# A change to a kernel

A Trainium2 kernel in Tile. Each change is traced through the code before it is run; then its result is given, and at the end why.

## The inputs

From the reference program:

~~~python
D_MODEL = 1024
BATCH = 1
SEQ = 512
DEPTH = 1
CHUNK = 64
D_MLSTM = D_MODEL // 2
D_POOL = D_MODEL - D_MLSTM
N_HEADS = 4
HEAD_DIM = D_MLSTM // N_HEADS
CONV_WIDTH = 4
POOL_WINDOWS = (2, 4, 8, 16)
N_POOL_GROUPS = len(POOL_WINDOWS)
POOL_GROUP_DIM = D_POOL // N_POOL_GROUPS
N_EXPERT_GROUPS = 4
EXPERTS_PER_GROUP = 8
N_EXPERTS = N_EXPERT_GROUPS * EXPERTS_PER_GROUP
TOP_K = 2
D_EXPERT = D_MODEL // 2
MOE_BLOCK = 128
EPS = 1e-6
COL_U = 0
COL_V = COL_U + D_MLSTM
COL_O = COL_V + D_MLSTM
COL_I = COL_O + D_MLSTM
COL_F = COL_I + N_HEADS
COL_P = COL_F + N_HEADS
IN_COLS = COL_P + D_POOL
DEPTH_2 = 2
N_A = DEPTH_2 // 2
N_B = DEPTH_2 - N_A
CHUNK_2 = 128
D_GATE = D_MODEL
N_GROUPS = 8
GROUP_DIM = D_GATE // N_GROUPS
N_HEADS_2 = 8
HEAD_DIM_2 = 64
V_DIM = 2 * HEAD_DIM_2
QK_WIDTH = N_HEADS_2 * 2 * HEAD_DIM_2
V_WIDTH = N_HEADS_2 * V_DIM
Q_BLOCK = 128
D_FF = int(math.ceil(8 * D_MODEL / 3 / 256) * 256)
_drawn_inputs = setup_inputs
def setup_inputs(seed=0):
    out = dict(first_inputs(seed))
    for name, value in second_inputs(seed + 1).items():
        if name != "x":
            out[name + "_2"] = value
    return out
def setup_inputs(seed=0):
    import zlib
    import numpy as np
    out = dict(_drawn_inputs(seed))
    spreads = {}
    factors = {'b_igate': 200.0,
     'b_router_group': 3.08,
     'b_router_expert': 2.745,
     'b_norm_2': 3.422,
     'b_lambda_2': 5.873,
     'b_subln_2': 3.441}
    for name, (base, spread) in spreads.items():
        noise = np.random.default_rng([zlib.crc32(name.encode()), seed]).standard_normal(out[name].shape)
        drawn = base * np.exp(spread * noise) if base else spread * noise
        out[name] = jnp.asarray(drawn.astype(out[name].dtype))
    for name, factor in factors.items():
        out[name] = (out[name] * factor).astype(out[name].dtype)
    return out
~~~

## The kernel

This version passes the check below. Parts that the changes do not touch are left out, as marked.

~~~python
import math
from contextlib import ExitStack
import numpy as np
import concourse.bass as bass
import concourse.bacc as bacc
import concourse.tile as tile
from concourse import mybir
from concourse.bass_utils import run_bass_kernel_spmd
F32 = mybir.dt.float32
F32R = mybir.dt.float32r
I32 = mybir.dt.int32
AF = mybir.ActivationFunctionType
OP = mybir.AluOpType
AX = mybir.AxisListType
S = 512
D = 1024
NT = 4
DT = 8
NH = 4
NE = 32
FF = 2816
EPS = 1e-6
LAM0 = 0.8 - 0.6 * math.exp(-0.3 * 1)
NEG = -1.0e30
BIG = 1 << 20
FSL = (12, 10)
NOVER = 8
def _chunks(w, kts, c0, n=512):
    return np.concatenate([w[k * 128:(k + 1) * 128, c0:c0 + n] for k in kts], axis=1)
def _col(v):
    return np.ascontiguousarray(np.reshape(v, (-1, 128)).T)
COLS = {}
# ... lines 33 to 39 left out
NCOL = _n
SMALL = {}
# ... lines 42 to 45 left out
NSMALL = _n
# ... lines 47 to 74 left out
COFF, CARR = _consts()
def _row_consts():
    pair = np.arange(96, dtype=np.float32)
    thr = 128.0 * (1 + np.arange(96) // 32)
    return np.concatenate([pair, thr, np.arange(1, NOVER + 1)]).astype(np.float32)[None, :]
def layout(a):
    w2, w1 = [], []
    ada = a["ada_w"][0]
    names = []
    def add2(name, arr):
        names.append(("w2", len(w2), name))
        w2.append(arr)
    def add1(name, arr):
        names.append(("w1", len(w1), name))
        w1.append(arr)
# ... lines 90 to 100 left out
    def full(name, w, groups):
        for g in range(groups):
            for h in range(2):
                add2(f"{name}{g}_{h}", _chunks(w, range(4 * h, 4 * h + 4), 512 * g))
# ... lines 105 to 157 left out
class Stream:
    PAIRS = (("w0", "w1"), ("w2", "w3"), ("t0", "t1"), ("t2", "t3"))
    def __init__(self, K, order):
        self.K, self.order = K, order
        self.loaded = self.split = self.next = self.free = 0
        self.raw, self.pair, self.turn, self.rturn = {}, {}, 0, 0
        self.done = set()
        self.ahead, self.npair = 0, 2
        self.stop = self.hold = len(order)
    def fill(self):
        while self.free in self.done:
            self.done.remove(self.free)
            self.free += 1
        while self.loaded < self.stop:
            i = self.loaded
            ap, n, kind, nraw, gain = self.order[i]
            if i >= self.free + nraw:
                break
            self.rturn %= nraw
            t = self.K.sb(f"r{self.rturn}", [128, 2048])
            self.rturn += 1
            self.K.nc.sync.dma_start(t[:, :n], ap)
            self.raw[i] = t
            self.loaded += 1
    def _split(self, i):
        ap, n, kind, _, gain = self.order[i]
        K = self.K
# ... lines 185 to 201 left out
    def get(self):
        i = self.next
        self.next += 1
        self.run(i)
        return self.pair.pop(i)
    def run(self, i=-1):
        while self.split < len(self.order):
            j, kind = self.split, self.order[self.split][2]
            if j > i and (j >= self.loaded or j >= self.hold or len(self.pair) > (self.ahead if kind == "expert" else min(self.ahead, 1)) - (i < 0)):
                break
            self._split(j)
            self.split += 1
            self.fill()
        self.fill()
class Kern:
    def __init__(self, ctx, tc, ap, where):
        self.tc, self.nc, self.ap, self.where = tc, tc.nc, ap, where
        self.pool = ctx.enter_context(tc.tile_pool(name="sb", bufs=1))
        self.pp = ctx.enter_context(tc.tile_pool(name="ps", bufs=1, space=bass.MemoryType.PSUM))
        self.dr = ctx.enter_context(tc.tile_pool(name="dr", bufs=1, space=bass.MemoryType.DRAM))
        ctx.enter_context(tc.manual_schedule())
        self.uid = 0
        self.half = 0
        self.bg, self.ada_w = [], []
        self.sq = {}
    def sb(self, tag, shape, dtype=F32, bufs=1):
        self.uid += 1
        return self.pool.tile(shape, dtype, name=f"{tag}_{self.uid}", tag=tag, bufs=bufs)
    def ps(self, i):
        self.uid += 1
        return self.pp.tile([128, 2, 512], F32, name=f"p{i}_{self.uid}", tag=f"p{i}", bufs=1)
    def bank(self, i):
        self.uid += 1
        return self.pp.tile([128, 512], F32, name=f"q{i}_{self.uid}", tag=f"q{i}", bufs=1)
    def banks4(self, i=None):
        if i is None:
            i = self.half
        self.half = 1 - i
        if i == 0:
            a, b = self.ps(0), self.ps(1)
            return [a[:, 0], a[:, 1], b[:, 0], b[:, 1]]
        a = self.ps(2)
        return [a[:, 0], a[:, 1], self.bank(0), self.bank(1)]
    def mm(self, out, l, r, start, stop):
        self.nc.tensor.matmul(out, lhsT=l, rhs=r, start=start, stop=stop)
    def mm3(self, out, l, r, start, stop):
        (lh, ll), (rh, rl) = l, r
        self.mm(out, lh, rh, start, False)
        self.mm(out, lh, rl, False, False)
        self.mm(out, ll, rh, False, stop)
    def act(self, out, in_, f=AF.Copy, **kw):
        return self.nc.scalar.activation(out, in_, f, **kw)
    def tt(self, out, a, b, op):
        return self.nc.vector.tensor_tensor(out=out, in0=a, in1=b, op=op)
    def ts(self, out, a, s1, s2=None, op0=OP.mult, op1=None):
        if s2 is None:
            return self.nc.vector.tensor_scalar(out, a, s1, None, op0=op0)
        return self.nc.vector.tensor_scalar(out, a, s1, s2, op0=op0, op1=op1)
    def stt(self, out, a, s, b, op0, op1, **kw):
        return self.nc.vector.scalar_tensor_tensor(out, a, s, b, op0=op0, op1=op1, **kw)
    def tpairs(self):
        r = []
        for i in range(4):
            t = self.sb(f"t{i}", [128, 2, 2, S], F32R)
            r += [(t[:, 0, 0], t[:, 0, 1]), (t[:, 1, 0], t[:, 1, 1])]
        return r
    def slot(self, i, shape, dtype=F32):
        return self.sb(f"a{i}", shape, dtype)
    def bc(self, ap, o, n):
        return bass.AP(tensor=ap.tensor, offset=ap.offset + o, ap=[[0, 128], [1, n]])
    def const(self, name):
        o, n = COFF[name]
        return self.cst[:, o:o + n]
    def col(self, name, i=0, n=1):
        o = COLS[name] + i
        return self.cols[:, o:o + n]
    def small_w(self, name, o, n):
        o += SMALL[name]
        return self.small[:, o:o + n]
    def rsqrt(self, s, n, tag):
        y = self.sb(tag + "y", [128, n])
        t = self.sb(tag + "t", [128, n])
        ti = t.bitcast(I32)
        self.nc.vector.tensor_scalar(ti, s.bitcast(I32), 1, None, op0=OP.logical_shift_right)
        self.nc.vector.tensor_scalar(y.bitcast(I32), ti, -1.0, 1597463007.0, op0=OP.mult, op1=OP.add)
        for _ in range(3):
            self.tt(t, y, y, OP.mult)
            self.stt(t, t, -0.5, s, OP.mult, OP.mult)
            self.stt(y, t, 1.5, y, OP.add, OP.mult)
        return y
    def bcast_cols(self, out, cols, n):
        for i in range(n):
            self.nc.tensor.transpose(out[:, i * 128:(i + 1) * 128], cols[:, i:i + 1].to_broadcast([128, 128]),
                                     self.const("ident"))
    def stats_add(self, x, dt, tag="sqacc", scale=1.0):
        if dt == 0:
            self.sq[tag] = self.sb(tag, [128, S])
            self.act(self.sq[tag], x, AF.Square, scale=scale)
        else:
            t = self.sb("sqt", [128, S], bufs=2)
            self.act(t, x, AF.Square, scale=scale)
            self.tt(self.sq[tag], self.sq[tag], t, OP.add)
    def sums(self, out, tag="sqacc"):
        for t in range(NT):
            self.mm(out[:, t:t + 1], self.sq[tag][:, t * 128:(t + 1) * 128], self.const("ones")[:, :1], True, True)
    def rstd(self, bank, tag="sqacc"):
        self.sums(bank, tag)
        ms = self.sb("ms", [128, NT])
        self.ts(ms, bank[:, :NT], 1.0 / D, EPS, OP.mult, OP.add)
        return self.rsqrt(ms, NT, "rs")
    def spread(self, bank, y):
        self.bcast_cols(bank, y, NT)
        r = self.sb("rstdB", [128, S])
        self.act(r, bank)
        return r
    def stats_done(self, bank, rcol=None):
        y = self.rstd(bank)
        if rcol is not None:
            self.nc.vector.tensor_copy(rcol, y)
        return self.spread(bank, y)
    def factor(self, f, at=(10, 22), rcol=None):
        def steps():
            for _ in range(at[0]):
                yield
            y = self.rstd(self.bank(0))
            if rcol is not None:
                self.nc.vector.tensor_copy(rcol, y)
            for _ in range(at[0], at[1]):
                yield
            f["r"] = self.spread(self.bank(0), y)
        self.bg.append(steps())
    def split_scaled(self, hi, lo, x, g):
        self.act(hi, x, AF.Copy, scale=g)
        self.stt(lo, x, g, hi, OP.mult, OP.subtract)
    def split(self, hi, lo, x):
        self.act(hi, x)
        self.tt(lo, x, hi, OP.subtract)
    def step(self):
        for g in list(self.bg):
            try:
                next(g)
            except StopIteration:
                self.bg.remove(g)
    def drain(self):
        while self.bg:
            self.step()
    def group(self, specs, acts, banks, weights_stationary=True, start=True, stop=True):
        for ci, kts in enumerate(specs):
            wh, wl = self.ws.get()
            units = [(i, o) for i in range(len(kts)) for o in range(4)]
            if ci == len(specs) - 1 and stop:
                units = [(i, o) for o in range(4) for i in range(len(kts))]
            for i, o in units:
                kt = kts[i]
                st = start and ci == 0 and i == 0
                sp = stop and ci == len(specs) - 1 and i == len(kts) - 1
                if weights_stationary:
                    c = slice(i * 512 + o * 128, i * 512 + o * 128 + 128)
                    self.mm3(banks[o], (wh[:, c], wl[:, c]), acts[kt], st, sp)
                else:
                    c, r = slice(o * 128, o * 128 + 128), slice(i * 512, i * 512 + 512)
                    self.mm3(banks[o], (acts[kt][0][:, c], acts[kt][1][:, c]), (wh[:, r], wl[:, r]), st, sp)
                self.step()
    def order(self):
        o = []
        def w(name, nraw=4, gain=None):
            k, i = self.where[name]
            o.append((self.ap[k][i], 2048 if k == "w2" else 1024, "split", nraw, gain))
# ... lines 370 to 387 left out
        def full(name, gs, gain=None):
            for g in gs:
                for h in range(2):
                    w(f"{name}{g}_{h}", 2, None if gain is None else (gain, 4 * h))
        def ffn(l):
            f0 = 0
            for s, n in enumerate(FSL):
                for q in range(f0 // 2, (f0 + n) // 2):
                    for h in range(2):
                        w(f"gu{l}_{q}_{h}", 2)
                for g in range(2):
                    for k0 in range(0, n, 4):
                        w(f"dn{l}_{s}_{g}_{k0}", 2)
                f0 += n
# ... lines 402 to 418 left out
        self.xT = self.sb("xT", [128, DT, S])
        for q in range(4):
            nc.sync.dma_start(self.xT[:, 2 * q:2 * q + 2].rearrange("p a t -> p (a t)"), ap["x"][:, q * 1024:(q + 1) * 1024])
        self.ws = Stream(self, self.order())
        self.ada_n = [0, 0]
        self.ada_t = [self.sb(f"r{2 + i}", [128, 2, D]) for i in range(2)]
        self.ada_fill(2)
        self.ws.stop = 1
        self.ws.fill()
        self.ada_fill()
        self.ws.stop = self.ws.hold = self.wide
# ... lines 430 to 440 left out
    def ada_buf(self, k):
        return self.ada_t[k % 4 // 2][:, k % 2]
    def ada_fill(self, most=48):
        done, k = self.ada_n
        while k < min(most, 48, done + 4):
            self.nc.sync.dma_start(self.ada_buf(k), self.ap["w_ada"][k])
            k += 1
        self.ada_n[1] = k
    def load_late(self):
        self.nc.sync.dma_start(self.cst[:, 256:], self.ap["consts"][:, 256:])
        self.nc.sync.dma_start(self.small, self.ap["small"])
    def tmp(self):
        return self.sb("ht", [128, S], bufs=2)
    def mixer(self):
        nc = self.nc
        xT = self.xT
# ... lines 457 to 464 left out
        def scales(j):
            self.modulation(self.mod[:, j:j + 1])
            self.modulation(self.mod[:, 8 + j:9 + j])
            m = self.mod[:, j:j + 9:8]
            self.tt(m, m, self.cols[:, COLS["ada_b"] + j:COLS["ada_b"] + j + 9:8], OP.add)
            self.stt(A1[:, j:j + 1], self.mod[:, j:j + 1], 1.0, self.col("norm1_g", j), OP.add, OP.mult)
# ... lines 471 to 475 left out
        for j in range(DT):
            if j < 2:
                self.tt(xr[j], xT[:, j], rB, OP.mult)
            else:
                nc.gpsimd.tensor_tensor(out=xr[j], in0=xT[:, j], in1=rB, op=OP.mult)
        hl = self.tpairs()
        banks = self.banks4(0) + self.banks4(1)
        def operand(j):
            kw = dict(scale=A1[:, j:j + 1], bias=self.mod[:, 8 + j:9 + j])
            t = self.tmp()
            self.act(hl[j][0], xr[j], AF.Identity, **kw)
            self.act(t, xr[j], AF.Identity, **kw)
            return t
        w = self.ws.get()
        t = operand(0)
        self.tt(hl[0][1], t, hl[0][0], OP.subtract)
        scales(1)
        t = operand(1)
        for j in range(DT):
            wh, wl = w
            if j < 6:
                scales(j + 2)
            if j < 7:
                w = self.ws.get()
                self.tt(hl[j + 1][1], t, hl[j + 1][0], OP.subtract)
            if j < 6:
                t = operand(j + 2)
            if j == 3:
                self.load_late()
            if j == 7:
                self.ws.ahead = 1
                self.ws.run()
            for o in (4, 5, 6, 7, 0, 1, 2, 3):
                c = slice(o * 128, o * 128 + 128) if o < 4 else slice(512, 548) if o == 4 else slice(548 + (o - 5) * 128, 676 + (o - 5) * 128)
                out = banks[o][:36] if o == 4 else banks[o]
                self.mm3(out, (wh[:, c], wl[:, c]), hl[j], j == 0, j == 7)
        gs = self.sb("gs", [36, S])
        self.act(gs, banks[4][:36])
        pr = [self.slot(10 + i, [128, 2, S]) for i in range(2)]
        praw, pw = [pr[0][:, 0], pr[0][:, 1], pr[1][:, 0]], pr[1][:, 1]
        for g in range(3):
            self.act(praw[g], banks[5 + g])
        vtt = [self.slot(4 + i, [128, 2, 2, 257]) for i in range(2)]
        vT = [vtt[t // 2][:, t % 2] for t in range(NT)]
        for t in vtt:
            nc.vector.memset(t[:, :, :, 128:129], 1.0)
        uct = [self.slot(i, [128, 2, S]) for i in range(2)]
        uc = [uct[h // 2][:, h % 2] for h in range(NH)]
        plt = [self.slot(2 + i, [128, 2, S]) for i in range(2)]
        pooled = [plt[g // 2][:, g % 2] for g in range(4)]
        ct = {}
        def tap(o):
            ct[o] = self.tmp()
            self.act(ct[o], banks[o], AF.Identity, scale=self.col("conv_w", 12 + o), bias=self.col("conv_b", o))
        def taps(o):
            t = ct[o]
            for k in (2, 1, 0):
                d = 3 - k
                self.stt(t[:, d:], banks[o][:, :S - d], self.col("conv_w", 4 * k + o), t[:, d:], OP.mult, OP.add)
        def silu(o):
            self.act(uc[o], ct[o], AF.Silu)
        def pool(g, raw):
            P = nc.gpsimd
            src = raw
            for k in range(g + 1):
                dst = pw if (g - k) % 2 == 0 else pooled[g]
                d = 1 << k
                P.tensor_tensor(out=dst[:, d:], in0=src[:, d:], in1=src[:, :S - d], op=OP.add)
                P.tensor_copy(dst[:, :d], src[:, :d])
                src = dst
            ic = COFF["invc"][0] + 16 * g
            out = pooled[g]
            P.tensor_scalar(out[:, 16:], src[:, 16:], 1.0 / (2 << g), None, op0=OP.mult)
            P.tensor_tensor(out=out[:, :16], in0=src[:, :16], in1=self.cst[:, ic:ic + 16], op=OP.mult)
            P.tensor_tensor(out=out, in0=out, in1=raw, op=OP.subtract)
        def side():
            g = self.gate_rows(gs)
            tap(0)
            next(g)
            taps(0)
            tap(1)
            next(g)
            taps(1)
            next(g)
            silu(0)
            silu(1)
            tap(2)
            tap(3)
            for _ in g:
                pass
            for _ in range(17):
                yield
            taps(2)
            taps(3)
            silu(2)
            silu(3)
            for g in range(3):
                pool(g, praw[g])
        self.bg.append(side())
        vb = self.banks4(1)
        self.group(self.HALVES, hl, vb, weights_stationary=False)
        for t in range(NT):
            v = vb[t].rearrange("p (a b e) -> p a b e", a=2, b=2)
            for i in range(2):
                self.act(vT[t][:, :, 129 * i:129 * i + 128], v[:, :, i])
        wh, wl = self.ws.get()
        p3 = self.ps(0)[:, 0]
        for k in range(8):
            c = slice(k * 128, k * 128 + 128)
            self.mm3(p3, (wh[:, c], wl[:, c]), hl[k], k == 0, k == 7)
        self.act(praw[0], p3)
        pool(3, praw[0])
        self.gate_cols()
        qk = []
        for h in range(NH):
            b = self.ps((h + 1) % 2)
            self.mm(b[:, 0], self.small_w("w_q", h * 128, 128), uc[h], True, True)
            self.mm(b[:, 1], self.small_w("w_k", h * 128, 128), uc[h], True, True)
            t = self.slot(6 + h, [128, 2, S])
            self.act(t[:, 0], b[:, 0], AF.Copy, scale=128.0 ** -0.5)
            self.act(t[:, 1], b[:, 1])
            qk.append((t[:, 0], t[:, 1]))
        bp = self.sb("bp", [128, 4])
        self.tt(bp, self.col("b_pool", 0, 4), self.col("pool_scale", 0, 4), OP.mult)
        def pool_out(g):
            b = self.ps(g % 2)[:, 0]
            self.mm(b, self.small_w("w_pool", g * 128, 128), pooled[g], True, True)
            self.act(pooled[g], b, AF.Identity, scale=self.col("pool_scale", g), bias=bp[:, g:g + 1])
        for g in range(3):
            pool_out(g)
        ada = self.ada(16, 48)
        yl = [None] * 8
        so = []
        self.pooled_done = False
        self.bg.append(self.mlstm(qk, vT, uc, so, yl, ada))
        ob = self.banks4(0)
        self.group(self.HALVES, hl, ob)
        sot = self.slot(10, [128, 2, S])
        so += [sot[:, 0], sot[:, 1], self.small_w("w_q", 0, S), self.small_w("w_k", 0, S)]
        for o in range(4):
            self.act(so[o], ob[o], AF.Sigmoid)
        for i in (2, 3):
            t = self.sb(f"t{i}", [128, 2, 2, S], F32R)
            yl[2 * i], yl[2 * i + 1] = (t[:, 0, 0], t[:, 0, 1]), (t[:, 1, 0], t[:, 1, 1])
        pool_out(3)
        for g in range(4):
            self.split(*yl[4 + g], pooled[g])
            self.step()
        self.pooled_done = True
        for g in range(2):
            bk = self.banks4(0)
            self.group(([4, 5, 6, 7],), yl, bk)
            for o in range(4):
                d = 4 * g + o
                self.stt(xT[:, d], bk[o], self.mod[:, 16 + d:17 + d], xT[:, d], OP.mult, OP.add)
        self.drain()
        self.G2 = self.sb("G2", [128, 8])
        self.stt(self.G2, self.mod[:, 24:32], 1.0, self.col("norm2_g", 0, 8), OP.add, OP.mult)
        self.h2t = [self.slot(i, [128, 2, S]) for i in range(4)]
        h2 = [self.h2t[dt // 2][:, dt % 2] for dt in range(DT)]
        def logits(dt):
            self.mm(self.lT[:36], self.small_w("w_r", dt * 36, 36), h2[dt], dt == 0, dt == 7)
        def shift():
            while self.ada_n[0] < 40:
                next(ada)
                yield
            self.lT = self.ps(0)[:, 0]
            sb = self.ps(1)
            for dt in range(DT):
                self.mm(sb[:, 0, :36], self.mod[:, 32 + dt:33 + dt].to_broadcast([128, 128]), self.small_w("w_r", dt * 36, 36), dt == 0, dt == 7)
            self.tt(self.rbias, self.rbias, sb[:, 0, :36], OP.add)
            yield
            shb = self.ps(1)
            for dt in range(DT):
                nc.tensor.transpose(shb[:, dt // 4, (dt % 4) * 128:(dt % 4) * 128 + 128], self.mod[:, 32 + dt:33 + dt].to_broadcast([128, 128]),
                                    self.const("ident"))
            self.shift = self.slot(8, [128, D])
            self.act(self.shift, shb.rearrange("p a b -> p (a b)"))
            yield
            for dt in range(4):
                logits(dt)
                yield
        for g in range(2):
            bk = self.banks4(g)
            if g == 1:
                self.bg.append(shift())
            self.group(([0, 1, 2, 3],), yl, bk)
            self.drain()
            for o in range(4):
                d = 4 * g + o
                self.stt(xT[:, d], bk[o], self.mod[:, 16 + d:17 + d], xT[:, d], OP.mult, OP.add)
                self.act(h2[d], xT[:, d], AF.Copy, scale=self.G2[:, d:d + 1])
                self.stats_add(xT[:, d], d)
                if g == 1:
                    logits(d)
        self.ada_gf = ada
        self.ws.ahead, self.ws.npair = 3, 4
    def modulation(self, out):
        t = self.ada_buf(self.ada_n[0])
        self.stt(t, t, 1.0, self.crow, OP.mult, OP.mult, accum_out=out)
        self.ada_n[0] += 1
        self.ada_fill()
    def ada(self, c0, c1):
        for c in range(c0, c1):
            self.modulation(self.mod[:, c:c + 1])
            if c % 8 == 7:
                m = self.mod[:, c - 7:c + 1]
                self.tt(m, m, self.col("ada_b", c - 7, 8), OP.add)
            yield
    def gate_rows(self, gs):
        nc = self.nc
        t = self.sb("E", [4, 2, S], bufs=2)
        fg, a = t[:, 0], t[:, 1]
        b, c = self.sb("W", [4, S], bufs=2), self.sb("W", [4, S], bufs=2)
        ig = gs[0:4]
        self.ts(ig, ig, self.gb[:, 0:1], None, OP.add)
        self.act(a, gs[32:36])
        self.ts(fg, a, self.gb[:, 1:2], None, OP.add)
        self.act(a, fg, AF.Abs)
        self.act(a, a, AF.Exp, scale=-1.0)
        yield
        self.ts(b, a, 1.0, None, OP.add)
        self.act(c, b, AF.Ln)
        yield
        self.stt(a, b, -1.0, a, OP.add, OP.subtract)
        self.act(b, c, AF.Exp, scale=-1.0)
        yield
        self.tt(a, a, b, OP.mult)
# ... lines 704 to 712 left out
        self.tt(fg, b, a, OP.subtract)
        self.td = self.sb("totd", [4, NH, NT])
        self.tt(self.td, self.const("ident")[:4, :4].unsqueeze(2).to_broadcast([4, NH, NT]),
                b[:, 127::128].unsqueeze(1).to_broadcast([4, NH, NT]), OP.mult)
    def gate_cols(self):
        nc = self.nc
        tr = self.bank(1)
        for t in range(NT):
            s = slice(t * 128, t * 128 + 128)
            nc.tensor.transpose(tr[:, 4 * t:4 * t + 4], self.gi[:, s], self.const("ident")[:4, :4])
            nc.tensor.transpose(tr[:, 16 + 4 * t:20 + 4 * t], self.gm[:, s], self.const("ident")[:4, :4])
        self.mm(tr[:, 32:48], self.const("ones")[:4, :], self.td.rearrange("p h c -> p (h c)"), True, True)
        g = self.sb("gcols", [128, 48])
        self.act(g, tr[:, :48])
        self.colx = self.sb("colx", [128, NT, NT, NH])
        tot = g[:, 32:48].rearrange("p (h c) -> p c h", h=NH)
        for j in range(NT):
            nc.vector.tensor_copy(self.colx[:, j, j], g[:, 4 * j:4 * j + 4])
            for c in range(j + 1, NT):
                self.tt(self.colx[:, j, c], self.colx[:, j, c - 1], tot[:, c - 1], OP.add)
        self.em = self.sb("em", [128, 16])
        self.act(self.em, g[:, 16:32], AF.Exp, scale=-1.0)
    def mlstm(self, qk, vT, uc, so, yl, ada):
        nc = self.nc
        num = [None] * NH
        Pa, Pb = self.slot(11, [128, 2, S]), self.sb("gs", [128, 256])
        P = [Pa[:, 0], Pa[:, 1, :384], Pb, Pa[:, 1, 384:]]
        sq = self.sb("msq", [128, NH, NT])
        dn = self.sb("mdn", [128, NH, NT])
        scl = self.sb("mscl", [128, NH, NT])
        def scores(h, j, bm):
            n = S - 128 * j
            sp = self.bank((j + 1) % 2)
            self.mm(sp[:, :n], qk[h][1][:, j * 128:(j + 1) * 128], qk[h][0][:, j * 128:], True, True)
            W = self.sb("W", [128, S], bufs=2)
            self.stt(W[:, :128], bm[:, j * 128:(j + 1) * 128], self.colx[:, j, j, h:h + 1], self.const("mneg"), OP.add, OP.add)
            self.act(W[:, :128], W[:, :128], AF.Exp)
            for c in range(j + 1, NT):
                self.act(W[:, (c - j) * 128:(c - j + 1) * 128], bm[:, c * 128:(c + 1) * 128], AF.Exp,
                         bias=self.colx[:, j, c, h:h + 1])
            self.tt(P[j], sp[:, :n], W[:, :n], OP.mult)
        def values(h, t, pv):
            a, i = h // 2, h % 2
            for j in range(t + 1):
                self.mm(pv[:, t // 2, (t % 2) * 256:(t % 2) * 256 + 129], P[j][:, (t - j) * 128:(t - j + 1) * 128],
                        vT[j][:, a, 128 * i:128 * i + 129], j == 0, j == t)
        def moments(h, pv):
            i = h % 2
            v = pv.rearrange("p a (b e) -> p a b e", b=2)
            num[h] = self.slot(6 + h, [128, NT, 128])
            self.act(num[h].rearrange("p (a b) e -> p a b e", a=2), v[:, :, :, i:i + 128])
            nc.vector.tensor_copy(dn[:, h].rearrange("p (a b) -> p a b", a=2), v[:, :, :, 128 * (1 - i)])
            for t in range(NT):
                junk = self.sb("sqt", [128, S], bufs=2)
                self.act(junk[:, :128], num[h][:, t], AF.Square, accum_out=sq[:, h, t:t + 1])
        def scales(h0):
            s = slice(h0, h0 + 2)
            f = lambda x: x[:, s].rearrange("p h t -> p (h t)")
            r, t = self.sb("mr", [128, 2, NT]), self.sb("mt", [128, 2, NT])
            self.stt(r, dn[:, s], -1.0, dn[:, s], OP.mult, OP.max)
            self.tt(r, r, self.em.rearrange("p (t h) -> p h t", h=NH)[:, s], OP.max)
            nc.vector.reciprocal(r, r)
            self.stt(t, sq[:, s], 1.0 / 128, r, OP.mult, OP.mult)
            self.tt(t, t, r, OP.mult)
            self.ts(t, t, EPS, None, OP.add)
            y = self.rsqrt(t.rearrange("p h t -> p (h t)"), 8, "mrs")
            self.tt(scl[:, s], y.rearrange("p (h t) -> p h t", h=2), r, OP.mult)
        def output(h):
            if h == 0:
                for i in range(2):
                    t = self.sb(f"t{i}", [128, 2, 2, S], F32R)
                    yl[2 * i], yl[2 * i + 1] = (t[:, 0, 0], t[:, 0, 1]), (t[:, 1, 0], t[:, 1, 1])
            for t in range(NT):
                self.act(num[h][:, t], num[h][:, t], AF.Copy, scale=scl[:, h, t:t + 1])
            b = self.bank(h % 2)
            for t in range(NT):
                nc.tensor.transpose(b[:, t * 128:(t + 1) * 128], num[h][:, t], self.const("ident"))
            t1 = self.tmp()
            nc.gpsimd.tensor_scalar(uc[h], uc[h], self.col("mlstm_skip", h), None, op0=OP.mult)
            self.stt(t1, b, self.col("mlstm_norm_g", h), uc[h], OP.mult, OP.add)
            self.tt(t1, t1, so[h], OP.mult)
            self.split(*yl[h], t1)
        for h in range(NH):
            bm0 = self.bank(0)
            self.mm(bm0, self.const("ident")[:4, h:h + 1].to_broadcast([4, 128]), self.bm, True, True)
            bm = self.sb("sqt", [128, S], bufs=2)
            self.act(bm, bm0)
            yield
            for j in range(NT):
                scores(h, j, bm)
                yield
            if h == 2:
                scales(0)
            next(ada)
            yield
            next(ada)
            yield
            pv = self.ps(2)
            for t in range(NT):
                values(h, t, pv)
                if t > 0:
                    next(ada)
                    yield
            moments(h, pv)
            yield
        scales(2)
        yield
        for h in range(NH):
            while not self.pooled_done:
                yield
            output(h)
            next(ada)
            yield
    def route(self):
        nc = self.nc
        h2 = [self.h2t[dt // 2][:, dt % 2] for dt in range(DT)]
        rs = self.rstd(self.bank(0))
        lT = self.sb("gs", [36, S])
        self.act(lT, self.lT[:36])
        lb = self.bank(1)
        for t in range(NT):
            nc.tensor.transpose(lb[:, t * 36:t * 36 + 36], lT[:, t * 128:(t + 1) * 128], self.const("ident")[:36, :36])
        self.h2d = self.dr.tile([S, D], F32, name="h2d")
        for t in range(NT):
            bk = self.ps((1, 2, 0)[t % 3])
            for dt in range(DT):
                nc.tensor.transpose(bk[:, dt // 4, (dt % 4) * 128:(dt % 4) * 128 + 128], h2[dt][:, t * 128:(t + 1) * 128],
                                    self.const("ident"))
            ht = self.slot(4 + t, [128, D])
            self.act(ht, bk.rearrange("p a b -> p (a b)"), AF.Copy, scale=rs[:, t:t + 1])
            nc.gpsimd.tensor_tensor(out=ht, in0=ht, in1=self.shift, op=OP.add)
            nc.sync.dma_start(self.h2d[t * 128:(t + 1) * 128], ht)
        self.xg = [self.slot(i, [128, D]) for i in range(3)]
        for x in self.xg:
            nc.gpsimd.memset(x, 0.0)
        L = self.sb("L", [128, NT, 36])
        self.tt(L, lb[:, :144].rearrange("p (t e) -> p t e", t=NT), rs.unsqueeze(2).to_broadcast([128, NT, 36]), OP.mult)
        self.tt(L, L, self.rbias.unsqueeze(1).to_broadcast([128, NT, 36]), OP.add)
        def first_max(v, n, w, tag):
            m = self.sb(tag + "m", [128, NT])
            nc.vector.tensor_reduce(m, v, AX.X, OP.max)
            oh = self.sb(tag + "o", [128, NT, n])
            self.tt(oh, v, m.unsqueeze(2).to_broadcast([128, NT, n]), OP.is_equal)
            self.tt(oh, oh, w.unsqueeze(1).to_broadcast([128, NT, n]), OP.mult)
            f = self.sb(tag + "f", [128, NT])
            nc.vector.tensor_reduce(f, oh, AX.X, OP.max)
            self.tt(oh, oh, f.unsqueeze(2).to_broadcast([128, NT, n]), OP.is_equal)
            return oh, m
# ... lines 861 to 869 left out
        A = self.slot(10, [128, 3, NT, 4, 8])
# ... lines 871 to 874 left out
        rk = self.bank(0)
        self.mm(rk[:, :128], self.const("lower"), Af[:, 2].rearrange("p t e -> p (t e)"), True, False)
        for u in range(3):
            self.mm(rk[:, u * 32 + 32:128], self.const("ones"), Af[:, 2, u].unsqueeze(1).to_broadcast([128, 3 - u, 32]), False, u == 2)
        pay = self.slot(11, [128, 2, NT, 32])
        po = COFF["pay"][0]
# ... lines 881 to 887 left out
        def table(blk):
            rb = rank
            if blk > 0:
                rb = self.sb("rankb", [128, 2, NT])
                self.ts(rb, rank, -128.0 * blk, None, OP.add)
            oh = self.slot(9, [128, 8, 128])
            self.tt(oh, self.const("slots").unsqueeze(1).to_broadcast([128, 8, 128]),
                    rb.rearrange("p k t -> p (k t)").unsqueeze(2).to_broadcast([128, 8, 128]), OP.is_equal)
            for i in range(8):
                self.mm(tab[:, blk * 32:blk * 32 + 32], oh[:, i], pay[:, i // NT, i % NT], i == 0, i == 7)
        def indices(w0, w1):
            n = w1 - w0
            T, z = self.sb(f"T{w0}", [128, n]), self.sb(f"Tz{w0}", [128, n])
            self.ts(z, tab[:, w0:w1], 0.0, float(BIG), OP.is_equal, OP.mult)
            self.stt(T, tab[:, w0:w1], -1.0, z, OP.add, OP.add)
            gidx, sidx = self.sb(f"gidx{w0}", [128, n], I32), self.sb(f"sidx{w0}", [128, n], I32)
            self.ts(z, T, 512.0, -512.0, OP.is_ge, OP.mult)
            self.tt(gidx, T, z, OP.add)
            nc.vector.tensor_copy(sidx, T)
            return gidx, sidx
        table(0)
        self.gidx, self.sidx = indices(0, 32)
        def later():
# ... lines 911 to 926 left out
            for t in range(NT):
                self.mm(tab[:, 128:160], self.const("ones"), Af[:, 2, t], t == 0, t == NT - 1)
            cnt = self.sb("cnt", [1, 32])
            self.act(cnt, tab[0:1, 128:160])
# ... lines 931 to 945 left out
            nc.vector.tensor_reduce(pr, lst, AX.X, OP.add)
            self.ts(ex, pr, 32.0, -32.0, OP.is_ge, OP.mult)
            self.tt(ex, ex, pr, OP.add)
            w = self.sb("exw", [1, NOVER])
            self.ts(w, pr, 64.0, -32.0, OP.is_ge, OP.mult)
            self.tt(ex, ex, w, OP.add)
            self.over = self.sb("overi", [1, 1 + 2 * NOVER], I32)
            nc.vector.tensor_copy(self.over, novf)
        self.route_later = later
    def gather(self, e):
        self.nc.gpsimd.indirect_dma_start(out=self.xg[e % 3], out_offset=None, in_=self.h2d[:, :],
                                          in_offset=bass.IndirectOffsetOnAxis(ap=self.gidx[:, e:e + 1], axis=0),
                                          bounds_check=S - 1, oob_is_err=False)
    def scatter(self, y, idx):
        self.nc.gpsimd.indirect_dma_start(out=self.y2[:, :], out_offset=bass.IndirectOffsetOnAxis(ap=idx, axis=0),
                                          in_=y, in_offset=None, bounds_check=2 * S - 1, oob_is_err=False)
    def experts(self):
        nc = self.nc
        self.y2 = self.dr.tile([2 * S, D], F32, name="y2")
        for e in range(2):
            self.gather(e)
        for _ in self.ada_gf:
            pass
        self.ws.stop = self.ws.hold = len(self.ws.order)
        self.ws.run()
        XT, ACT = {}, {}
        def x_t(e):
            b = self.ps(1)
            x = self.xg[e % 3]
            for k in range(8):
                nc.tensor.transpose(b[:, k // 4, (k % 4) * 128:(k % 4) * 128 + 128], x[:, k * 128:(k + 1) * 128], self.const("ident"))
            th = self.slot(3 + 2 * (e % 2), [128, D], F32R)
            tl = self.slot(4 + 2 * (e % 2), [128, D], F32R)
            f = b.rearrange("p a b -> p (a b)")
            self.act(th, f)
            self.tt(tl, f, th, OP.subtract)
            XT[e] = (th, tl)
        def gu(e, h, banks):
            th, tl = XT[e]
            for g in range(2):
                wh, wl = self.ws.get()
                for i in range(4):
                    k = 4 * h + i
                    c, r = slice(k * 128, k * 128 + 128), slice(i * 512, i * 512 + 512)
                    self.mm3(banks[:, g], (th[:, c], tl[:, c]), (wh[:, r], wl[:, r]), k == 0, k == 7)
        def act_t(e):
            b = self.bank(0)
            a = ACT[e]
            for k in range(4):
                nc.tensor.transpose(b[:, k * 128:k * 128 + 128], a[:, k * 128:(k + 1) * 128], self.const("ident"))
            t = self.slot(7 + e % 2, [128, 2, 512], F32R)
            self.act(t[:, 0], b)
            self.tt(t[:, 1], b, t[:, 0], OP.subtract)
            ACT[e] = t
        def down(e):
            t = ACT.pop(e)
            b = self.ps(2)
            for g in range(2):
                wh, wl = self.ws.get()
                for k in range(4):
                    c, r = slice(k * 128, k * 128 + 128), slice(k * 512, k * 512 + 512)
                    self.mm3(b[:, g], (t[:, 0, c], t[:, 1, c]), (wh[:, r], wl[:, r]), k == 0, k == 3)
            yo = self.slot(9 + e % 2, [128, D])
            self.act(yo, b.rearrange("p a b -> p (a b)"))
            self.scatter(yo, self.sidx[:, e:e + 1])
        x_t(0)
        self.route_later()
        for e in range(NE + 1):
            if e < NE:
                banks = self.ps(0)
                gu(e, 0, banks)
            if e > 0:
# ... lines 1018 to 1030 left out
    def overflow(self):
        nc, tc = self.nc, self.tc
        _, (n,) = nc.values_load_multi_w_load_instructions(self.over[0:1, 0:1], min_val=0, max_val=NOVER)
        with tc.For_i(0, n, 1) as i:
# ... lines 1035 to 1045 left out
            nc.gpsimd.indirect_dma_start(out=x, out_offset=None, in_=self.h2d[:, :],
                                         in_offset=bass.IndirectOffsetOnAxis(ap=gi[:, 0:1], axis=0),
                                         bounds_check=S - 1, oob_is_err=False)
            b = self.ps(1)
            for k in range(8):
                nc.tensor.transpose(b[:, k // 4, (k % 4) * 128:(k % 4) * 128 + 128], x[:, k * 128:(k + 1) * 128], self.const("ident"))
            xt = self.slot(1, [128, D])
            self.act(xt, b.rearrange("p a b -> p (a b)"))
            def weights(c):
                w = self.sb(f"t{c % 2}", [128, 2048])
                nc.sync.dma_start(w, self.ap["we"][bass.ds(e * 6 + c, 1)].rearrange("o p c -> (o p) c"))
                return w
            gub = self.ps(0)
            for c in range(4):
                w = weights(c)
                for k in range(4):
                    kk = 4 * (c // 2) + k
                    self.mm(gub[:, c % 2], xt[:, kk * 128:kk * 128 + 128], w[:, k * 512:(k + 1) * 512], kk == 0, kk == 7)
            sg = self.slot(11, [128, 2, 512])
            self.act(sg[:, 0], gub[:, 0], AF.Silu)
# ... lines 1066 to 1070 left out
            self.act(at, b)
            yb = self.ps(2)
            for g in range(2):
                w = weights(4 + g)
                for k in range(4):
                    self.mm(yb[:, g], at[:, k * 128:k * 128 + 128], w[:, k * 512:(k + 1) * 512], k == 0, k == 3)
            yo = self.slot(9, [128, D])
            self.act(yo, yb.rearrange("p a b -> p (a b)"))
# ... lines 1079 to 1081 left out
        xT = self.xT
# ... lines 1083 to 1091 left out
        hl = self.tpairs()
# ... lines 1093 to 1100 left out
    HALVES = ([0, 1, 2, 3], [4, 5, 6, 7])
    def gmlp(self, hl):
        nc = self.nc
        xT = self.xT
# ... lines 1105 to 1128 left out
        def residual():
            r = self.spread(self.ps(2)[:, 0], f["r1"])
            for dt in range(DT):
                self.stt(xT[:, dt], xT[:, dt], self.col("final_g", dt), r, OP.mult, OP.mult)
# ... lines 1133 to 1174 left out
        return self.residual_stage(self.HALVES, zl, lambda d: self.col("ffn_norm_2", d))
    def residual_stage(self, specs, acts, gain=None, last=True, plain=False):
        hl = self.tpairs() if gain is not None or plain else None
        for g in range(2):
# ... lines 1179 to 1192 left out
        return hl
    def ffn(self, l, hl, gain=None, plain=False):
        f = {}
        self.factor(f)
# ... lines 1197 to 1215 left out
        return nxt
    def attention(self, hl):
        nc = self.nc
        lam = self.sb("gs", [1, 384])
# ... lines 1220 to 1277 left out
    def heads(self, qT, kT, v, nlam, sg, ol):
# ... lines 1279 to 1282 left out
        def scores(h, t, Lh):
# ... lines 1284 to 1288 left out
            E = self.sb("E", [128, 2, S], bufs=2)
# ... lines 1290 to 1301 left out
        def turn(h, t, E):
            n = (t + 1) * 128
            tp = self.bank(0)
            for j in range(t + 1):
                nc.tensor.transpose(tp[:, j * 128:(j + 1) * 128], E[:, 0, j * 128:(j + 1) * 128], self.const("ident"))
            self.act(aTb[h % 2][:, 0:t + 1, t * 128:(t + 1) * 128], tp[:, :n].rearrange("p (j t) -> p j t", t=128))
        def values(h):
            av = self.bank(1)
            for j in range(NT):
                self.mm(av[:, j * 128:], v[j][:, h * 128:(h + 1) * 128], aTb[h % 2][:, j, j * 128:], j == 0, j == NT - 1)
            t = self.sb("sqt", [128, S], bufs=2)
            self.act(t, av, AF.Square)
            self.act(oT[:, h % 3], av)
            return t
        def squares(h, t):
            b = self.bank(1)
            for j in range(NT):
                self.mm(b[:, j:j + 1], t[:, j * 128:(j + 1) * 128], self.const("ones")[:, :1], True, True)
            self.ts(ssq[:, h % 2], b[:, :NT], 1.0 / 128, EPS, OP.mult, OP.add)
        def norm(h, y):
            b = self.bank(1)
            self.bcast_cols(b, y[:, (h % 2) * 4:(h % 2) * 4 + 4], NT)
            t = self.tmp()
            self.stt(t, oT[:, h % 3], sg, b, OP.mult, OP.mult)
            a = self.slot(h // 2 + 4 * (h % 2), [128, 2, S], F32R)
            ol[h] = (a[:, 0], a[:, 1])
            self.split(*ol[h], t)
# ... lines 1329 to 1343 left out
        late, before = None, None
        for h in range(8):
# ... lines 1346 to 1349 left out
            for t in range(NT):
                E = scores(h, t, Lh)
# ... lines 1352 to 1363 left out
    def finish(self):
        rB = self.stats_done(self.bank(0))
        for dt in range(DT):
            if dt % 2 == 0:
                t = self.sb("E", [128, 2, S], bufs=2)
            self.stt(t[:, dt % 2], self.xT[:, dt], self.col("final_norm_2", dt), rB, OP.mult, OP.mult)
            (self.nc.sync if dt % 2 else self.nc.scalar).dma_start(self.ap["out"][dt], t[:, dt % 2])
NRAW, AHEAD = 4, (1, 3)
def build(nc, ap, where, dbg=None):
    with tile.TileContext(nc) as tc, ExitStack() as ctx:
        K = Kern(ctx, tc, ap, where)
# ... lines 1375 to 1380 left out
        hl = K.combine()
        hl = K.gmlp(hl)
        hl = K.ffn(0, hl, plain=True)
        hl = K.attention(hl)
        K.ffn(1, hl)
        K.finish()
def program(arrs, where, dbg=()):
    nc = bacc.Bacc("TRN2", target_bir_lowering=False, num_devices=1)
    ap = {}
    for n, v in arrs.items():
        ap[n] = nc.dram_tensor(f"in_{n}", v.shape, mybir.dt.from_np(v.dtype), kind="ExternalInput").ap()
    ap["out"] = nc.dram_tensor("out_0_dram", (DT, 128, S), F32, kind="ExternalOutput").ap()
    build(nc, ap, where, {n: nc.dram_tensor("dbg_" + n, s, F32, kind="ExternalOutput").ap() for n, s in dbg})
    return nc
def kernel(**inputs):
    arrs, where = layout({k: np.asarray(v) for k, v in inputs.items()})
    nc = program(arrs, where)
    r = run_bass_kernel_spmd(nc, [{f"in_{n}": v for n, v in arrs.items()}], core_ids=[0])
    out = r.results[0]["out_0_dram"]
    return np.ascontiguousarray(out.reshape(D, S).T).reshape(1, S, D)
~~~

## The check

Each version is built for the chip and then run in the instruction-level simulator with its race detector on. The run must end, and the outputs must be finite and agree with the reference within bounds. A version can fail by a data race, a semaphore race, a deadlock, NaN or inf, wrong values, a read of memory that it has not written, or a refusal by the build. The simulator fills memory that was never written with NaN and refuses most reads of bytes that still belong to an earlier tile. Tile gives a tile its slot at its first write; tiles of one tag take their slots in the order in which the code first writes them, while other ready work may be reordered; a deadlock over slots is found when the kernel is built.

## Change 1, to the kernel above

~~~diff
--- before.py
+++ after.py
@@ -579,30 +579,33 @@
             for i in range(2):
                 self.act(vT[t][:, :, 129 * i:129 * i + 128], v[:, :, i])
         wh, wl = self.ws.get()
-        p3 = self.ps(0)[:, 0]
+        b = self.ps(0)
         for k in range(8):
             c = slice(k * 128, k * 128 + 128)
-            self.mm3(p3, (wh[:, c], wl[:, c]), hl[k], k == 0, k == 7)
-        self.act(praw[0], p3)
+            self.mm3(b[:, 0], (wh[:, c], wl[:, c]), hl[k], k == 0, k == 7)
+        self.act(praw[0], b[:, 0])
         pool(3, praw[0])
-        self.gate_cols()
+        bp = self.sb("bp", [128, 4])
+        self.tt(bp, self.col("b_pool", 0, 4), self.col("pool_scale", 0, 4), OP.mult)
+        def pool_out(g, b):
+            self.mm(b, self.small_w("w_pool", g * 128, 128), pooled[g], True, True)
+            self.act(pooled[g], b, AF.Identity, scale=self.col("pool_scale", g), bias=bp[:, g:g + 1])
         qk = []
-        for h in range(NH):
-            b = self.ps((h + 1) % 2)
+        def query_key(h, b):
             self.mm(b[:, 0], self.small_w("w_q", h * 128, 128), uc[h], True, True)
             self.mm(b[:, 1], self.small_w("w_k", h * 128, 128), uc[h], True, True)
             t = self.slot(6 + h, [128, 2, S])
             self.act(t[:, 0], b[:, 0], AF.Copy, scale=128.0 ** -0.5)
             self.act(t[:, 1], b[:, 1])
             qk.append((t[:, 0], t[:, 1]))
-        bp = self.sb("bp", [128, 4])
-        self.tt(bp, self.col("b_pool", 0, 4), self.col("pool_scale", 0, 4), OP.mult)
-        def pool_out(g):
-            b = self.ps(g % 2)[:, 0]
-            self.mm(b, self.small_w("w_pool", g * 128, 128), pooled[g], True, True)
-            self.act(pooled[g], b, AF.Identity, scale=self.col("pool_scale", g), bias=bp[:, g:g + 1])
-        for g in range(3):
-            pool_out(g)
+        pool_out(0, b[:, 1])
+        query_key(0, self.ps(2))
+        pool_out(1, self.bank(0))
+        self.gate_cols()
+        query_key(1, self.ps(1))
+        pool_out(2, self.bank(0))
+        query_key(2, self.ps(2))
+        query_key(3, self.ps(0))
         ada = self.ada(16, 48)
         yl = [None] * 8
         so = []
@@ -617,7 +620,7 @@
         for i in (2, 3):
             t = self.sb(f"t{i}", [128, 2, 2, S], F32R)
             yl[2 * i], yl[2 * i + 1] = (t[:, 0, 0], t[:, 0, 1]), (t[:, 1, 0], t[:, 1, 1])
-        pool_out(3)
+        pool_out(3, self.ps(0)[:, 0])
         for g in range(4):
             self.split(*yl[4 + g], pooled[g])
             self.step()
@@ -629,6 +632,8 @@
                 d = 4 * g + o
                 self.stt(xT[:, d], bk[o], self.mod[:, 16 + d:17 + d], xT[:, d], OP.mult, OP.add)
         self.drain()
+        while self.ada_n[0] < 32:
+            next(ada)
         self.G2 = self.sb("G2", [128, 8])
         self.stt(self.G2, self.mod[:, 24:32], 1.0, self.col("norm2_g", 0, 8), OP.add, OP.mult)
         self.h2t = [self.slot(i, [128, 2, S]) for i in range(4)]
@@ -636,9 +641,6 @@
         def logits(dt):
             self.mm(self.lT[:36], self.small_w("w_r", dt * 36, 36), h2[dt], dt == 0, dt == 7)
         def shift():
-            while self.ada_n[0] < 40:
-                next(ada)
-                yield
             self.lT = self.ps(0)[:, 0]
             sb = self.ps(1)
             for dt in range(DT):
@@ -655,21 +657,34 @@
             for dt in range(4):
                 logits(dt)
                 yield
+        def rest():
+            for _ in ada:
+                yield
+                yield
+        def late_shift():
+            for _ in range(7):
+                yield
+            yield from shift()
+        self.bg.append(rest())
         for g in range(2):
             bk = self.banks4(g)
             if g == 1:
-                self.bg.append(shift())
+                while self.ada_n[0] < 40:
+                    next(ada)
+                self.bg.append(late_shift())
             self.group(([0, 1, 2, 3],), yl, bk)
-            self.drain()
+            if g == 1:
+                self.drain()
             for o in range(4):
                 d = 4 * g + o
                 self.stt(xT[:, d], bk[o], self.mod[:, 16 + d:17 + d], xT[:, d], OP.mult, OP.add)
+                self.stats_add(xT[:, d], d)
                 self.act(h2[d], xT[:, d], AF.Copy, scale=self.G2[:, d:d + 1])
-                self.stats_add(xT[:, d], d)
                 if g == 1:
                     logits(d)
-        self.ada_gf = ada
         self.ws.ahead, self.ws.npair = 3, 4
+        self.ws.stop = len(self.ws.order)
+        self.ws.fill()
     def modulation(self, out):
         t = self.ada_buf(self.ada_n[0])
         self.stt(t, t, 1.0, self.crow, OP.mult, OP.mult, accum_out=out)
@@ -792,6 +807,7 @@
             self.stt(t1, b, self.col("mlstm_norm_g", h), uc[h], OP.mult, OP.add)
             self.tt(t1, t1, so[h], OP.mult)
             self.split(*yl[h], t1)
+        left = [0, 1]
         for h in range(NH):
             bm0 = self.bank(0)
             self.mm(bm0, self.const("ident")[:4, h:h + 1].to_broadcast([4, 128]), self.bm, True, True)
@@ -803,7 +819,10 @@
                 yield
             if h == 2:
                 scales(0)
-            next(ada)
+            if h == 3 and self.pooled_done:
+                output(left.pop(0))
+            else:
+                next(ada)
             yield
             next(ada)
             yield
@@ -811,17 +830,18 @@
             for t in range(NT):
                 values(h, t, pv)
                 if t > 0:
-                    next(ada)
+                    if h == 3 and self.pooled_done and t == 2:
+                        output(left.pop(0))
+                    elif t < 3:
+                        next(ada)
                     yield
             moments(h, pv)
             yield
         scales(2)
-        yield
-        for h in range(NH):
-            while not self.pooled_done:
-                yield
+        while not self.pooled_done:
+            yield
+        for h in left + [2, 3]:
             output(h)
-            next(ada)
             yield
     def route(self):
         nc = self.nc
@@ -964,9 +984,7 @@
         self.y2 = self.dr.tile([2 * S, D], F32, name="y2")
         for e in range(2):
             self.gather(e)
-        for _ in self.ada_gf:
-            pass
-        self.ws.stop = self.ws.hold = len(self.ws.order)
+        self.ws.hold = len(self.ws.order)
         self.ws.run()
         XT, ACT = {}, {}
         def x_t(e):
~~~

### Trace

1. The hunks in order.
 - Mixer, after the v projection: `b = self.ps(0)` replaces `p3`. `pool_out(g, b)` and `query_key(h, b)` take their bank as a parameter; the new tiles taken for them have tags p0, p1, p2, q0 and a6 to a9. `bp` and `gate_cols` (q1) move.
 - `pool_out(3, ...)` goes from p1 to p0.
 - After the first drain, `while self.ada_n[0] < 32` is added before G2.
 - `shift` loses its ada loop. `rest`, `late_shift` and the g test around `self.drain()` are new. `stats_add` moves before the h2 write.
 - The end of mixer gets `ws.stop = len(order)` and `ws.fill()` (tags r0 to r3), and `ada_gf` goes.
 - mlstm: `left`, early `output` calls, fewer `next(ada)`.
 - experts: only `hold` is raised before `run()`.

2. Are the PSUM tiles before mlstm free when taken?
 - `banks` held p0, p1, p2, q0, q1, and `side` read p1 last with `taps(2)`, `taps(3)`. `side` yields 17 times and the vb group has 32 steps, so those reads are emitted.
 - vb (p2, q0, q1) is read by the vT copies.
 - p0 is then `b`: half 0 for the eight mm3 groups, half 1 for `pool_out(0)`. A [128,2,512] fp32 tile is two 2 KiB banks, so ScalarE reading half 0 meets no TensorE write in that bank, and each start flag clears its own bank only, as the Trainium skill's PSUM page states.
 - The rest run p2, q0, q1 (gate_cols), p1, q0, p2, p0. Each earlier tile of a tag has its readers emitted before the next one. No tile waits on a later one.

3. Do the moved reads have their data? pooled[0..2] and uc[0..3] come from `side`, which is finished. `bp` is written before the first `pool_out`. `gate_cols` reads gi, gm and td of gate_rows, which `side` exhausts with `for _ in g`. `qk` is appended in order 0, 1, 2, 3, so the head index stays right. The w_q and w_k columns are overwritten through `so` only after the ob group. This closes.

4. Run mlstm by steps.
 - A head yields 1 + 4 + 2 + 3 + 1 = 11 times: h0 is steps 1-11, h1 12-22, h2 23-33, h3 34-44.
 - The ob group takes 32 steps and the four splits take 33-36, then `pooled_done` is set. Step 39 is h3's first ada place: `output(0)`. Step 40: next(ada). Step 41 (t=1): next(ada). Step 42 (t=2): `output(1)`. Step 43 (t=3): none. Step 44: moments. Steps 45 and 46: scales(2) with output(2), then output(3).
 - These fall in the first yl group, steps 37-52.

5. Is `output(0)` at step 39 too early?
 - It reads scl[:, 0], written by `scales(0)` at h == 2; dn, sq and num of heads 0 and 1 exist then.
 - `so[0]` is written after the ob group.
 - It takes t0 and t1, whose old hl pairs were last read by the ob group at step 16.
 - The running group reads acts 4 to 7 (t2, t3) only, so yl[0..3] being filled mid-group harms nothing.
 - PSUM: `output(0)` uses q0, whose last tile was `scores(3, 3)`, already read by its tt. `output(1)` uses q1 while pv sits in p2 and bk in p0 and p1. The open accumulations are in other banks.
 - P[j] is in a11 and gs, which output does not touch. Closed by these disjoint tags.

6. Does the ada generator run out, or are columns read too early?
 - Heads 0 to 2 take 4 each (2, plus t=1 and t=2), making 12; h3 takes 2. So ada_n = 16 + 14 = 30.
 - mod[16:24] is read by the first residual after step 52. Column 23 is the eighth call, at the end of head 1, and its bias add is in the same `next`. Closed.
 - mod[24:32] for G2 needs column 31: the added while makes two calls, and the second also adds ada_b. Closed. No call passes 32 items, so no StopIteration arises inside mlstm.

7. `rest` and `late_shift`.
 - `rest` calls ada on odd steps. The g=0 group has 16 steps, so 8 calls give ada_n = 40, with the bias of 32..39 added at column 39. The while for 40 finds nothing.
 - With g=1, another 8 calls reach 48, and the drain ends `rest`. The ada generator is suspended whenever it is called, never re-entered.
 - `late_shift` yields 7 times. Step 8 starts `shift` with lT = p0 and sb = p1, both freed by the g=0 residual reads; bk for g=1 is p2, q0, q1.
 - Step 9 takes a8, whose num[2] was read by output(2). Steps 10-13 run logits(0..3), whose h2 was written after g=0.
 - Then the drain precedes logits(4..7), so start at dt 0 and stop at dt 7 hold in one bank.

8. Could skipping the drain at g=0 leave mlstm work behind? The earlier `self.drain()` emptied bg before `rest` was appended. Only `rest` is left over, and it writes mod columns from 32, not those the residual reads. `stats_add` before the h2 `act` changes only ScalarE order; both read xT[:, d] after its stt, and sqacc is first written at d = 0. Closed.

9. Does the early `ws.fill()` overwrite ada data?
 - The ada buffers are the r2 and r3 tiles. At the call ada_n is 48 by step 7, so every modulation is emitted, and a new r2 tile waits for those readers. Shapes match: 2 × 1024 and 2048 floats.
 - The load waits on nothing emitted later, so the sync queue's following h2d stores cannot be in a cycle with it.
 - `hold` still equals `wide`, so any `run` before experts cannot split into t-tagged pairs.

10. In experts, `run()` now finds loaded entries where it earlier would have hit `j >= self.loaded`.
 - With ahead = 3 and i = -1, it splits while len(pair) <= 2: three pairs before `x_t(0)`. The first get adds a fourth, matching npair = 4; the next split reuses the first pair only after its matmuls are emitted.
 - The old users of t0 to t3 are the yl tiles, last read in the g=1 group.
 - `_split` and `later` are left out; nothing printed has `later` needing a t or w tile. The printed users of `ada_gf` are both removed.

11. Operands and space: no new tag or larger shape appears. GpSimd gets no PSUM operand. `pool_out` receives a [128,512] view each time.

12. Forecast: no fault was found. The riskiest new access is the r2/r3 load at mixer's end; it is closed by `self.drain()` at g == 1 exhausting `rest`. Next is `output(0)` at step 39, closed by `scales(0)` at h == 2 and by the finished ob group. What doubt remains lies in the omitted lines around split and route. The version is expected to pass.

Verdict before the run: it passes the check (chance of passing: 91 in 100).

### Result

The version passed the check.

## Why change 1 passed

A near version read memory that it had not written, or went out of bounds:

~~~text
RuntimeError: Attempt to read data for sbuf tensor mod_13_93 (id: 18) accessed memory that's partially uninitialized
~~~

From that version to this one:

~~~diff
--- before.py
+++ after.py
@@ -633,4 +633,6 @@
                 self.stt(xT[:, d], bk[o], self.mod[:, 16 + d:17 + d], xT[:, d], OP.mult, OP.add)
         self.drain()
+        while self.ada_n[0] < 32:
+            next(ada)
         self.G2 = self.sb("G2", [128, 8])
         self.stt(self.G2, self.mod[:, 24:32], 1.0, self.col("norm2_g", 0, 8), OP.add, OP.mult)
@@ -664,6 +666,4 @@
                 yield
             yield from shift()
-        while self.ada_n[0] < 32:
-            next(ada)
         self.bg.append(rest())
         for g in range(2):
~~~

The easiest place to break was `self.stt(self.G2, self.mod[:, 24:32], ...)`, which needs `mod` columns 24 to 31.

`ada(16, 48)` writes one column per `next(ada)`. The changed `mlstm` makes four calls in each of heads 0 to 2. In head 3, `pooled_done` is already true at step 39, so `output(left.pop(0))` takes two of the places and `elif t < 3` drops the call at t == 3, leaving two calls. With no call after the outputs, that is 14 calls: columns 16 to 29, and `ada_n` is 30. The kernel before made five calls per head and one per output, 24 in all, so `ada_n` stood at 40.

The added `while self.ada_n[0] < 32: next(ada)` comes before the G2 read and writes columns 30 and 31. The second call also adds `ada_b` to columns 24 to 31.

The near version had the same loop only after that read. Its message, a read of `mod_13_93` that is "partially uninitialized", fits: six of the eight columns were written. The message does not name the reader, but only the loop's place differs, and the G2 `stt` is the only read of `mod` between its two places. The rule comes from the checker and the message: for a read such as this `stt`'s, bytes must be written before they are read. A later write in program order cannot supply them.

The trace in hindsight. The forecast was right. Step 6 decided it: it counted 14 calls, `ada_n` = 30, and found the two added calls before G2. Step 4's schedule supports that count.

Step 10 is false in "The old users of t0 to t3 are the yl tiles, last read in the g=1 group" of the h2 loop. That holds for t0 and t1 (yl[0..3]); t2 and t3 (yl[4..7]) are last read earlier, by the `([4, 5, 6, 7],)` groups. The reuse stays safe.

Step 10 also rested on left-out lines: `_split`, `later`, and the entries of `order` taken to be of kind "expert". Step 12 ranked the r2/r3 load as riskiest, though the near run shows the G2 columns were as exposed. The result settles the doubt about split and route for the simulator only; the chip was not run.

To carry over. When calls to a generator that fills columns are removed or moved, count the calls made before each reader, on the branch actually taken, and check that the catch-up loop stands before the first read of the last column.
